# A change to a kernel

A Trainium2 kernel in Tile for eight cores. Each change is traced through the code before it is run; then its result is given, and at the end why.

## The inputs

From the reference program:

~~~python
D_MODEL = 1024
BATCH = 1
SEQ = 1024
DEPTH = 1
GRID_W = 64
CTX_LEN = 256
N_MOD = 6
EPS = 1e-6
NEG_INF = -1e30
HEAD_DIM = 64
NA_WIDTH = D_MODEL // 2
NA_HEADS = NA_WIDTH // HEAD_DIM
LRU_WIDTH = D_MODEL // 4
LRU_HEADS = 4
LRU_BLOCK = LRU_WIDTH // LRU_HEADS
SC_WIDTH = D_MODEL - NA_WIDTH - LRU_WIDTH
COL_Q = 0
COL_K = COL_Q + NA_WIDTH
COL_V = COL_K + NA_WIDTH
COL_RX = COL_V + NA_WIDTH
COL_RG = COL_RX + LRU_WIDTH
COL_SB = COL_RG + LRU_WIDTH
COL_SC = COL_SB + SC_WIDTH
COL_SX = COL_SC + SC_WIDTH
IN_WIDTH = COL_SX + SC_WIDTH
LRU_CONV = 4
LRU_CONV_LEFT = 2
RG_C = 8.0
SC_CONV = 3
SC_CONV_LEFT = 1
WIN_R = 8
WIN_C = 16
Q_COLS = 16
K_COLS = 32
N_EXPERTS = 16
N_GROUPS = 4
E_PER_GROUP = N_EXPERTS // N_GROUPS
TOP_K = 2
D_EXPERT = 512
kernel_name = 'hybrid_na_rglru_shortconv_moe_dit'
~~~

The reference program's inputs, by name, type and shape, before any split over the cores:

~~~text
x: bfloat16 [1, 1024, 1024]
c: bfloat16 [1, 1024]
ctx: bfloat16 [1, 256, 1024]
c_ctx: bfloat16 [1024]
w_ada: bfloat16 [1, 1024, 6144]
b_ada: bfloat16 [1, 6144]
norm_mix_g: bfloat16 [1, 1024]
w_in: bfloat16 [1, 1024, 2816]
lru_conv_w: bfloat16 [1, 4, 256]
lru_conv_b: bfloat16 [1, 256]
rg_w: bfloat16 [1, 2, 2, 4, 64, 64]
rg_b: bfloat16 [1, 2, 2, 256]
rg_lam: bfloat16 [1, 2, 256]
na_rpb: bfloat16 [1, 8, 15, 31]
sc_conv_w: bfloat16 [1, 3, 256]
sc_conv_b: bfloat16 [1, 256]
mix_out_g: bfloat16 [1, 1024]
w_out: bfloat16 [1, 1024, 1024]
norm_ffn_g: bfloat16 [1, 1024]
w_router: bfloat16 [1024, 16]
b_router: bfloat16 [16]
w_gate: bfloat16 [1, 16, 1024, 512]
w_up: bfloat16 [1, 16, 1024, 512]
w_down: bfloat16 [1, 16, 512, 1024]
final_g: bfloat16 [1024]
~~~

## The kernel

This version passes the check below. Parts that the changes do not touch are left out, as marked.

~~~python
import numpy as np
import ml_dtypes
import concourse.bass as bass
from concourse import mybir
A = mybir.AluOpType
F = mybir.ActivationFunctionType
X = mybir.AxisListType.X
bf = mybir.dt.bfloat16
f32 = mybir.dt.float32
ALL = ("core_a", "core_b", "hbm")
G8 = [list(range(8))]
CAP = 48
# ... lines 13 to 34 left out
KC0 = [0, 8, 24, 32]
COLCLS = [0, 1, 1, 2]
def _consts():
    b16 = lambda a: np.ascontiguousarray(a).astype(ml_dtypes.bfloat16)
    ident = np.eye(128)
# ... lines 40 to 49 left out
    pack = b16(np.concatenate([ident, upper, grp, iota, addi], axis=1))
    sel = np.zeros((8, 128, 64))
# ... lines 52 to 56 left out
    for rh in range(2):
        for cb in (0, 1, 3):
            m = np.full((8, 16, 12, 32), NEG)
            for r_ in range(8):
                row = rh * 8 + 7 - r_
                r0 = min(max(row - 4, 0), 8)
                for c_ in range(16):
                    col = cb * 16 + 15 - c_
                    c0 = min(max(col - 8, 0), 48)
                    for j in range(12):
                        kr = rh * 4 + j
                        if r0 <= kr < r0 + 8:
                            lo = c0 - KC0[cb]
# ... lines 70 to 72 left out
def kernel(tc, ins, outs):
    nc = tc.nc
    V, S, P, T, Y = nc.vector, nc.scalar, nc.gpsimd, nc.tensor, nc.sync
    pid = nc.sync.partition_id()
    pack_np, sel_np, masks_np = _consts()
    pack_d = nc.inline_tensor(pack_np, name="k_pack")
    sel_d = nc.inline_tensor(sel_np, name="k_sel")
    masks_d = nc.inline_tensor(masks_np, name="k_masks")
# ... lines 81 to 84 left out
    with tc.sbuf_pool(name="per", bufs=1) as per, tc.psum_pool(name="ps", bufs=2) as ps:
        def mm():
            return ps.tile([128, 512], f32, tag="mm", name="mm")
        def big():
            return ps.tile([128, 1024], f32, tag="s", name="s")
        def tt():
            return ps.tile([128, 1024], bf, tag="t", name="t")
        def tf():
            return ps.tile([128, 512], f32, tag="t", name="tf")
        x_sb = per.tile([128, 1024], bf, name="x_sb")
# ... lines 95 to 101 stand in the diff
        g5b = per.tile([128, 1024], bf, name="g5b")
        vT = per.tile([128, 64], f32, name="vT")
        mhalf = per.tile([128, 1], f32, name="mhalf")
        wrA = per.tile([128, 8, 16], f32, name="wrA")
        cb16 = per.tile([128, 16], f32, name="cb16")
        yr = per.tile([128, 8, 128], f32, name="yr")
        ident = pack[:, 0:128]
        upper = pack[:, 128:256]
# ... lines 110 to 112 left out
        V.memset(mhalf[:], -0.5)
        identf = per.tile([128, 128], f32, name="identf")
        with tc.sbuf_pool(name="ea", bufs=1) as ea:
            with tc.sbuf_pool(name="e0", bufs=1) as e0:
                ctx_sb = e0.tile([32, 1024], bf, name="ctx_sb")
                vr = e0.tile([64, 128], bf, name="vr")
                vr2 = e0.tile([16, 128], bf, name="vr2")
                wi_raw = e0.tile([128, 2816], bf, name="wi_raw")
                wa = e0.tile([128, 8, 768], bf, name="wa")
# ... lines 122 to 130 stand in the diff
                S.dma_start(out=vr[24:32, :], in_=ins["norm_mix_g"][0].rearrange("(a b) -> a b", b=128))
                S.dma_start(out=vr[32:40, :], in_=ins["norm_ffn_g"][0].rearrange("(a b) -> a b", b=128))
                og = ins["mix_out_g"][0]
# ... lines 134 to 165 stand in the diff
                V.tensor_copy(identf[:], ident)
                S.activation(junk[:], x_sb[:], F.Square, accum_out=ms[:, 0:1])
                S.activation(junk[0:32, :], ctx_sb[:], F.Square, accum_out=ms[0:32, 1:2])
                for (n, i) in ((128, 0), (32, 1)):
                    V.tensor_scalar(out=rs[0:n, i : i + 1], in0=ms[0:n, i : i + 1], scalar1=1 / 1024, scalar2=1e-6, op0=A.mult, op1=A.add)
                    P.tensor_tensor(out=rs[0:n, i : i + 1], in0=rs[0:n, i : i + 1], in1=mhalf[0:n, :], op=A.pow)
                pt = tt()
                pc = tt()
# ... lines 174 to 220 stand in the diff
                S.activation(th[:], vT[:, 0:16], F.Tanh, scale=0.5)
                V.tensor_scalar(out=th[:], in0=th[:], scalar1=1.0, scalar2=0.5, op0=A.add, op1=A.mult)
                V.tensor_tensor(out=condf[:], in0=th[:], in1=vT[:, 0:16], op=A.mult)
                V.tensor_copy(cond[:, 0, :], condf[:])
                V.tensor_tensor(out=cond[:, 1, :], in0=condf[:], in1=cond[:, 0, :], op=A.subtract)
                condv = cond[:].rearrange("p a (w k) -> p k a w", w=2)
                pm = mm()
                for m in range(6):
# ... lines 229 to 263 stand in the diff
                bu2 = ea.tile([128, 5], f32, name="bu2")
                for (n, c0, c1) in ((0, 0, 4), (64, 4, 5)):
                    V.tensor_copy(bu2[n:128, c0:c1], pb[n:128, 0:10].rearrange("p (i a) -> p a i", a=2)[:, 0, c0:c1])
                    V.tensor_tensor(out=bu[n:128, c0:c1], in0=bu2[n:128, c0:c1], in1=pb[n:128, 0:10].rearrange("p (i a) -> p a i", a=2)[:, 1, c0:c1], op=A.add)
                m48b = ea.tile([128, 24], bf, name="m48b")
                V.tensor_copy(m48b[:], m48[:, 0, 24:48])
                gfb = e0.tile([128, 1024], bf, name="gfb")
                Y.dma_start(out=gfb[:], in_=ins["norm_ffn_g"][0].partition_broadcast(128))
                for ci, (dst, lo) in enumerate(((g2b, 16), (shb2, 24), (afb, 32), (g5b, 40))):
                    pr = big()
                    for k in range(8):
                        if ci == 0:
                            T.matmul(pr[:, k * 128 : k * 128 + 128], lhsT=m48[:, 0, lo + k : lo + k + 1].to_broadcast([128, 128]), rhs=identf[:], start=True, stop=True)
                        else:
                            T.matmul(pr[:, k * 128 : k * 128 + 128], lhsT=m48b[:, lo - 24 + k : lo - 23 + k].to_broadcast([128, 128]), rhs=ident, start=True, stop=True)
                    for h in range(2):
                        o_ = slice(h * 512, h * 512 + 512)
                        if ci == 2:
                            V.scalar_tensor_tensor(out=afb[:, o_], in0=pr[:, o_], scalar=1.0, in1=gfb[:, o_], op0=A.add, op1=A.mult)
# ... lines 283 to 291 stand in the diff
                sb_ = e1.tile([32, 1024], f32, name="sb_")
                CX = e1.tile([32, 1026], f32, name="CX")
                ysend = e1.tile([128, 1024], f32, name="ysend")
                for t_, a, b in ((RXs, 0, 2), (RXs, 1026, 1027), (RXc, 0, 2), (RXc, 258, 259), (CX, 0, 1), (CX, 1025, 1026)):
                    P.memset(t_[:, a:b], 0.0)
                def proj(out, w, c0, c1, rhs):
                    for z in range(2):
                        for k in range(8):
                            T.matmul(out, lhsT=w[:, z, k, c0:c1], rhs=rhs(k), start=z == 0 and k == 0, stop=z == 1 and k == 7)
# ... lines 301 to 315 stand in the diff
                for i in (1, 0, 2):
                    for h in range(2):
                        t0 = h * 512
                        pu = mm()
                        proj(pu[:], wl, i * 128, i * 128 + 128, lambda k: xk(k)[:, h * 4 : h * 4 + 4, 0:128])
                        ut = wk.tile([128, 512], f32, name="ut")
                        V.tensor_tensor(
                            out=ut[:].rearrange("p (r t) -> p r t", t=128),
                            in0=pu[:].rearrange("p (r t) -> p r t", t=128),
                            in1=rsr[:, h * 4 : h * 4 + 4, 0:128],
# ... lines 326 to 368 stand in the diff
                rgw = e1.tile([128, 2, 2, 32], bf, name="rgw")
                for z in range(2):
                    for g in range(2):
                        Y.dma_start(out=rgw[z * 64 : z * 64 + 64, g], in_=ins["rg_w"][0].rearrange("d g h c e -> g (h c) d e")[g])
                hb = e1.tile([64, 2], f32, name="hb")
                V.tensor_scalar(out=hb[:], in0=v2[0:64, 5:7], scalar1=0.5, scalar2=None, op0=A.mult)
                sp = e1.tile([64, 4], f32, name="sp")
                lam = v2[0:64, 7:8]
# ... lines 377 to 417 left out
                hh = ti
                V.tensor_tensor_scan(hh[:], aa[:], bb[:], 0.0, A.mult, A.add)
                hr = bb[0:32, 0:1024]
                S.copy(hr, hh[32:64, 256:1280][:, ::-1])
                P.tensor_tensor(out=hr, in0=hr, in1=hh[0:32, 256:1280], op=A.add)
                V.tensor_tensor(out=ysend[64:96, :], in0=hr, in1=gel[:], op=A.mult)
                sc = e1.tile([32, 1024], f32, name="sc")
                V.tensor_scalar(out=sc[:], in0=CX[:, 0:1024], scalar1=v2[0:32, 8:9], scalar2=v2[0:32, 11:12], op0=A.mult, op1=A.add)
# ... lines 426 to 478 stand in the diff
            P.tensor_copy(wrf[:], wrb[:])
            af = ea.tile([128, 8], f32, name="af")
            V.scalar_tensor_tensor(out=af[:], in0=m48[:, 0, 32:40], scalar=1.0, in1=vT[:, 32:40], op0=A.add, op1=A.mult)
            P.tensor_tensor(out=wrA[:], in0=wrf[:], in1=af[:].unsqueeze(2).to_broadcast([128, 8, 16]), op=A.mult)
            brt = ea.tile([1, 16], bf, name="brt")
            Y.dma_start(out=brt[:], in_=ins["b_router"][:].unsqueeze(0))
            pcr = mm()
            for k in range(8):
                T.matmul(pcr[0:1, 0:16], lhsT=m48[:, 0, 24 + k : 25 + k], rhs=wrf[:, k, :], start=k == 0, stop=k == 7)
            crow = ea.tile([1, 16], f32, name="crow")
            V.tensor_tensor(out=crow[:], in0=pcr[0:1, 0:16], in1=brt[:], op=A.add)
            onesf = ea.tile([1, 128], f32, name="onesf")
            V.memset(onesf[:], 1.0)
            pcr2 = mm()
            T.matmul(pcr2[:, 0:16], lhsT=onesf[:], rhs=crow[:], start=True, stop=True)
# ... lines 494 to 505 stand in the diff
            V.tensor_tensor(out=y2[:], in0=yr[:], in1=yr[:], op=A.mult)
            pg = mm()
            for r in range(8):
                T.matmul(pg[:, 0:128], lhsT=grpf[:], rhs=y2[:, r, :], start=r == 0, stop=r == 7)
            rg = la.tile([128, 128], f32, name="rg")
            V.tensor_scalar(out=rg[:], in0=pg[:, 0:128], scalar1=1e-6, scalar2=None, op0=A.add)
            P.tensor_tensor(out=rg[:], in0=rg[:], in1=mhalf[:].to_broadcast([128, 128]), op=A.pow)
            yh = la.tile([128, 2, 8, 128], bf, name="yh")
# ... lines 514 to 522 left out
            x1 = la.tile([128, 1024], f32, name="x1")
            for h in range(2):
                o_ = slice(h * 512, h * 512 + 512)
# ... lines 526 to 577 left out
            xg = []
            for hf in range(2):
                xd = la.tile([128, 8, 4, 2 * CAP], bf, name=f"xd{hf}")
                for d4 in range(4):
# ... lines 582 to 585 left out
                    for h in range(2):
                        src = pd[:, h * 512 : h * 512 + 8 * CAP].rearrange("p (s f) -> p s f", s=4)
# ... lines 588 to 593 left out
                with tc.collective(replica_groups=G8, shared_outs=[xg_[:]], sems=1) as cc:
                    (recv,) = cc.sems
                    inc = cc.remote_dma_broadcast_einops(xg_[:], xd[:].rearrange("p s d f -> p s (d f)"), remote_sem=recv, rearrange="R p S f -> S p R f")
                    cc.wait_inc(recv, inc, acquire=[xg_[:]])
# ... lines 598 to 600 left out
            for j in range(2):
# ... lines 602 to 606 left out
                )
                for t in range(NSL):
                    i = j * NSL + t
                    T.transpose(pw[:, i * 128 : i * 128 + 128], Dw[:, j, t].rearrange("p r s -> p (r s)"), ident)
            Wt = la.tile([128, 2 * NSL, 128], bf, name="Wt")
            V.tensor_copy(Wt[:].rearrange("p a b -> p (a b)"), pw[:, 0 : 2 * NSL * 128])
            yg = []
            for j in range(2):
# ... lines 615 to 624 stand in the diff
                        out=hid[:, m].rearrange("p t r s -> p r t s"),
                        in0=sg[:].rearrange("p (r t s) -> p r t s", r=8, s=16),
                        in1=pgu[:, 512 : 512 + 8 * CAP].rearrange("p (r t s) -> p r t s", r=8, s=16),
                        op=A.mult,
                    )
                ye = la.tile([128, NSL, 1024], bf, name=f"ye{j}")
                for t in range(NSL):
                    for h in range(2):
# ... lines 633 to 640 left out
                with tc.collective(replica_groups=G8, shared_outs=[yg_[:]], sems=1) as cc:
                    (recv,) = cc.sems
                    inc = cc.remote_dma_broadcast_einops(
                        yg_[:].rearrange("p t d -> p (t d)"), ye[:].rearrange("p t d -> p (t d)"), remote_sem=recv, rearrange="R (S a) f -> S (R a) f"
                    )
                    cc.wait_inc(recv, inc, acquire=[yg_[:]])
                yg.append(yg_)
            pf = big()
            for h in range(2):
                for i in range(2 * NSL):
# ... lines 651 to 657 stand in the diff
            ob = la.tile([128, 1024], bf, name="ob")
            V.scalar_tensor_tensor(out=ob[:], in0=x2[:], scalar=st[:, 6:7], in1=fgb[:], op0=A.mult, op1=A.mult)
            oe = la.tile([128, 8, 1024], bf, name="oe")
            with tc.collective(replica_groups=G8, shared_outs=[oe[:]], sems=1) as cc:
                (recv,) = cc.sems
                inc = cc.remote_dma_broadcast_einops(oe[:], ob[:], remote_sem=recv, repeat="R p f -> S p R f")
                cc.wait_inc(recv, inc, acquire=[oe[:]])
            Y.dma_start(out=outs[0][0].rearrange("(r p) d -> p r d", p=128), in_=oe[:])
~~~

## The check

Each version is built for the chip and then run in the instruction-level simulator with its race detector on. The run must end, and the outputs must be finite and agree with the reference within bounds. A version can fail by a data race, a semaphore race, a deadlock, NaN or inf, wrong values, a read of memory that it has not written, or a refusal by the build. The simulator fills memory that was never written with NaN and refuses most reads of bytes that still belong to an earlier tile. Tile gives a tile its slot at its first write; tiles of one tag take their slots in the order in which the code first writes them, while other ready work may be reordered; a deadlock over slots is found when the kernel is built.

## Change 1, to the kernel above

~~~diff
--- before.py
+++ after.py
@@ -95,7 +95,7 @@
         pack = per.tile([128, pack_np.shape[1]], bf, name="pack")
         wo = per.tile([128, 8, 1024], bf, name="wo")
         wg = per.tile([128, 2, 8, 512], bf, name="wg")
-        wu = per.tile([128, 2, 8, 512], bf, name="wu")
+        wu0 = per.tile([128, 8, 512], bf, name="wu0")
         g2b = per.tile([128, 1024], f32, name="g2b")
         shb2 = per.tile([128, 1024], bf, name="shb2")
         afb = per.tile([128, 1024], bf, name="afb")
@@ -122,9 +122,14 @@
                 sel = ea.tile([128, 64], bf, name="sel")
                 P.memset(vr[:], 0.0)
                 P.memset(vr2[:], 0.0)
+                Y.dma_start(out=pack[:, 0:128], in_=pack_d[:, 0:128])
                 Y.dma_start(out=x_sb[:], in_=ins["x"][0])
                 Y.dma_start(out=ctx_sb[:], in_=ins["ctx"][0])
-                Y.dma_start(out=pack[:], in_=pack_d[:])
+                wav = ins["w_ada"][0].rearrange("(k p) n -> p k n", p=128)
+                Y.dma_start(out=wa[:, 0:4], in_=wav[:, 0:4])
+                Y.dma_start(out=wa[:, 4:8], in_=wav[:, 4:8])
+                Y.dma_start(out=wi_raw[:], in_=ins["w_in"][0])
+                Y.dma_start(out=pack[:, 128:], in_=pack_d[:, 128:])
                 S.dma_start(out=vr[0:8, :], in_=ins["c"][0].rearrange("(a b) -> a b", b=128))
                 S.dma_start(out=vr[8:16, :], in_=ins["c_ctx"][:].rearrange("(a b) -> a b", b=128))
                 S.dma_start(out=vr[16:22, :], in_=ins["b_ada"][0].rearrange("(a b) -> a b", b=128))
@@ -134,32 +139,6 @@
                 S.dma_start(out=vr[40:48, 0:64], in_=og[0:512].rearrange("(a b) -> a b", b=64))
                 S.dma_start(out=vr[40:48, 64:96], in_=og[512:768].rearrange("(a b) -> a b", b=32))
                 S.dma_start(out=vr[40:48, 96:128], in_=og[768:1024].rearrange("(a b) -> a b", b=32))
-                Y.dma_start(out=wi_raw[:], in_=ins["w_in"][0])
-                Y.dma_start(out=wa[:], in_=ins["w_ada"][0].rearrange("(k p) n -> p k n", p=128))
-                for z in (0, 64):
-                    P.dma_start(out=vr2[0:4, z : z + 64], in_=ins["lru_conv_w"][0])
-                    P.dma_start(out=vr2[4:5, z : z + 64], in_=ins["lru_conv_b"][:])
-                    P.dma_start(out=vr2[5:7, z : z + 64].rearrange("g (d c) -> g d c", d=2), in_=ins["rg_b"][0].rearrange("d g c -> g d c"))
-                    P.dma_start(out=vr2[7:8, z : z + 64].rearrange("g (d c) -> g d c", d=2), in_=ins["rg_lam"][:])
-                P.dma_start(out=vr2[8:11, 0:32], in_=ins["sc_conv_w"][0])
-                P.dma_start(out=vr2[11:12, 0:32], in_=ins["sc_conv_b"][:])
-                Y.dma_start(out=sel[:], in_=sel_d[bass.ds(pid, 1)].rearrange("a p f -> (a p) f"))
-                rb = e0.tile([1, 832], bf, name="rb")
-                V.memset(rb[:], 0.0)
-                Y.dma_start(out=rb[:, 160:640].rearrange("a (r c) -> a r c", c=32)[:, :, 0:31], in_=ins["na_rpb"][0])
-                rb_d = nc.dram_tensor("rb_d", [832], bf)
-                Y.dma_start(out=rb_d[:].unsqueeze(0), in_=rb[:])
-                mk = e0.tile([128, 6, 384], bf, name="mk")
-                tb = ea.tile([128, 6, 384], bf, name="tb")
-                Y.dma_start(out=mk[:], in_=masks_d[:])
-                for rh in range(2):
-                    for cc, off in enumerate((0, -8, -16)):
-                        base = 160 + 32 * (rh * 4 - rh * 8 + 7 - 7) + off + 15 - 15
-                        Y.dma_start(
-                            out=tb[:, rh * 3 + cc, :],
-                            in_=bass.AP(rb_d[:].tensor, base, [[32, 8], [1, 16], [1, 384]]),
-                        )
-                P.tensor_tensor(out=tb[:], in0=tb[:], in1=mk[:], op=A.add)
                 ms = ea.tile([128, 2], f32, name="ms")
                 rs = ea.tile([128, 2], f32, name="rs")
                 junk = e0.tile([128, 1024], bf, name="junk")
@@ -174,47 +153,18 @@
                 for k in range(8):
                     T.transpose(pt[:, k * 128 : k * 128 + 128], x_sb[:, k * 128 : k * 128 + 128], ident)
                     T.transpose(pc[:, k * 32 : k * 32 + 32], ctx_sb[:, k * 128 : k * 128 + 128], ident[0:32, 0:32])
-                xT = []
+                xs, xT = [], []
                 for h in range(2):
-                    xs = e0.tile([128, 4, 160], bf, name=f"xs{h}")
-                    V.tensor_copy(xs[:, :, 0:128], pt[:, h * 512 : h * 512 + 512].rearrange("p (k t) -> p k t", t=128))
-                    S.copy(xs[:, :, 128:160], pc[:, h * 128 : h * 128 + 128].rearrange("p (k t) -> p k t", t=32))
-                    xr = ea.tile([128, 8, 640], bf, name=f"xr{h}")
-                    with tc.collective(replica_groups=G8, shared_outs=[xr[:]], sems=1) as cc:
-                        (recv,) = cc.sems
-                        inc = cc.remote_dma_broadcast_einops(xr[:], xs[:].rearrange("p k t -> p (k t)"), remote_sem=recv, repeat="R p f -> S p R f")
-                        cc.wait_inc(recv, inc, acquire=[xr[:]])
-                    xT.append(xr)
-                prs = mm()
-                T.matmul(prs[:, 0:128], lhsT=rs[:, 0:1].to_broadcast([128, 128]), rhs=identf[:], start=True, stop=True)
-                T.matmul(prs[:, 128:160], lhsT=rs[0:32, 1:2].to_broadcast([32, 128]), rhs=identf[0:32, 0:32], start=True, stop=True)
-                rsb = e0.tile([128, 160], f32, name="rsb")
-                V.tensor_copy(rsb[:], prs[:, 0:160])
-                rsr = ea.tile([128, 8, 160], f32, name="rsr")
-                with tc.collective(replica_groups=G8, shared_outs=[rsr[:]], sems=1) as cc:
-                    (recv,) = cc.sems
-                    inc = cc.remote_dma_broadcast_einops(rsr[:], rsb[:], remote_sem=recv, repeat="R p f -> S p R f")
-                    cc.wait_inc(recv, inc, acquire=[rsr[:]])
+                    xs_ = e0.tile([128, 4, 160], bf, name=f"xs{h}")
+                    V.tensor_copy(xs_[:, :, 0:128], pt[:, h * 512 : h * 512 + 512].rearrange("p (k t) -> p k t", t=128))
+                    S.copy(xs_[:, :, 128:160], pc[:, h * 128 : h * 128 + 128].rearrange("p (k t) -> p k t", t=32))
+                    xs.append(xs_)
+                    xT.append(ea.tile([128, 8, 640], bf, name=f"xr{h}"))
                 def xk(k):
                     return xT[k // 4][:, :, (k % 4) * 160 : (k % 4) * 160 + 160]
-                ws = e0.tile([128, 8, 384], bf, name="ws")
-                V.tensor_copy(ws[:, :, 0:192].rearrange("p s (j c) -> p s j c", j=3), wi_raw[:, 0:1536].rearrange("p (j s c) -> p s j c", j=3, s=8))
-                V.tensor_copy(
-                    ws[:, :, 192:256].rearrange("p (h t) c -> p h t c", t=2),
-                    wi_raw[:, 1536:1792].rearrange("p (h c) -> p h c", c=64).unsqueeze(2).to_broadcast([128, 4, 2, 64]),
-                )
-                V.tensor_copy(ws[:, :, 256:384].rearrange("p s (j c) -> p s j c", j=4), wi_raw[:, 1792:2816].rearrange("p (j s c) -> p s j c", j=4, s=8))
-                wr = e0.tile([128, 8, 384], bf, name="wr")
-                with tc.collective(replica_groups=G8, shared_outs=[wr[:]], sems=1) as cc:
-                    (recv,) = cc.sems
-                    inc = cc.remote_dma_broadcast_einops(wr[:], ws[:], remote_sem=recv, rearrange="R p S f -> S p R f")
-                    cc.wait_inc(recv, inc, acquire=[wr[:]])
                 pv = tt()
                 T.transpose(pv[:, 0:64], vr[:], ident[0:64, 0:64])
-                T.transpose(pv[:, 64:80], vr2[:], ident[0:16, 0:16])
                 V.tensor_copy(vT[:], pv[:, 0:64])
-                v2 = ea.tile([128, 16], f32, name="v2")
-                V.tensor_copy(v2[:], pv[:, 64:80])
                 th = ea.tile([128, 16], f32, name="th")
                 condf = ea.tile([128, 16], f32, name="condf")
                 cond = ea.tile([128, 2, 16], bf, name="cond")
@@ -229,35 +179,87 @@
                     for k in range(8):
                         T.matmul(pm[:, 4 * m : 4 * m + 4], lhsT=wa[:, k, m * 128 : m * 128 + 128], rhs=condv[:, k], start=k == 0, stop=k == 7)
                 msend = ea.tile([128, 12], f32, name="msend")
-                V.tensor_copy(msend[:].rearrange("p (w m) -> p w m", w=2), pm[:, 0:24].rearrange("p (m a w) -> p a w m", a=2, w=2)[:, 0])
-                V.tensor_tensor(out=msend[:].rearrange("p (w m) -> p w m", w=2), in0=msend[:].rearrange("p (w m) -> p w m", w=2), in1=pm[:, 0:24].rearrange("p (m a w) -> p a w m", a=2, w=2)[:, 1], op=A.add)
-                V.tensor_tensor(
-                    out=msend[:].rearrange("p (w m) -> p w m", w=2),
-                    in0=msend[:].rearrange("p (w m) -> p w m", w=2),
-                    in1=vT[:, 16:22].unsqueeze(1).to_broadcast([128, 2, 6]),
-                    op=A.add,
+                mv = msend[:].rearrange("p (w m) -> p w m", w=2)
+                pmv = pm[:, 0:24].rearrange("p (m a w) -> p a w m", a=2, w=2)
+                V.tensor_tensor(out=mv, in0=pmv[:, 0], in1=vT[:, 16:22].unsqueeze(1).to_broadcast([128, 2, 6]), op=A.add)
+                V.tensor_tensor(out=mv, in0=mv, in1=pmv[:, 1], op=A.add)
+                ws = e0.tile([128, 8, 384], bf, name="ws")
+                for (o, lo) in ((0, 512), (64, 1024)):
+                    V.tensor_copy(ws[:, :, o : o + 64], wi_raw[:, lo : lo + 512].rearrange("p (s c) -> p s c", s=8))
+                S.activation(ws[:, :, 128:192], wi_raw[:, 0:512].rearrange("p (s c) -> p s c", s=8), F.Copy, scale=0.125)
+                S.copy(
+                    ws[:, :, 192:256].rearrange("p (h t) c -> p h t c", t=2),
+                    wi_raw[:, 1536:1792].rearrange("p (h c) -> p h c", c=64).unsqueeze(2).to_broadcast([128, 4, 2, 64]),
                 )
+                V.tensor_copy(ws[:, :, 256:384].rearrange("p s (j c) -> p s j c", j=4), wi_raw[:, 1792:2816].rearrange("p (j s c) -> p s j c", j=4, s=8))
+                wr = e0.tile([128, 8, 384], bf, name="wr")
                 mr = ea.tile([128, 8, 12], f32, name="mr")
-                with tc.collective(replica_groups=G8, shared_outs=[mr[:]], sems=1) as cc:
-                    (recv,) = cc.sems
-                    inc = cc.remote_dma_broadcast_einops(mr[:], msend[:], remote_sem=recv, repeat="R p f -> S p R f")
-                    cc.wait_inc(recv, inc, acquire=[mr[:]])
+                rsg = ea.tile([128, 8, 2], f32, name="rsg")
+                with tc.collective(replica_groups=G8, shared_outs=[xT[0][:], xT[1][:], wr[:], mr[:], rsg[:]], sems=5) as cc:
+                    AG = "R p f -> S p R f"
+                    i0 = cc.remote_dma_broadcast_einops(xT[0][:], xs[0][:].rearrange("p k t -> p (k t)"), remote_sem=cc.sems[0], repeat=AG)
+                    i1 = cc.remote_dma_broadcast_einops(rsg[:], rs[:], remote_sem=cc.sems[1], repeat=AG)
+                    i2 = cc.remote_dma_broadcast_einops(mr[:], msend[:], remote_sem=cc.sems[2], repeat=AG)
+                    i3 = cc.remote_dma_broadcast_einops(wr[:], ws[:], remote_sem=cc.sems[3], rearrange="R p S f -> S p R f")
+                    i4 = cc.remote_dma_broadcast_einops(xT[1][:], xs[1][:].rearrange("p k t -> p (k t)"), remote_sem=cc.sems[4], repeat=AG)
+                    cc.wait_inc(cc.sems[0], i0, acquire=[xT[0][:]])
+                    cc.wait_inc(cc.sems[1], i1, acquire=[rsg[:]])
+                    cc.wait_inc(cc.sems[2], i2, acquire=[mr[:]])
+                    cc.wait_inc(cc.sems[3], i3, acquire=[wr[:]])
+                    cc.wait_inc(cc.sems[4], i4, acquire=[xT[1][:]])
+                for z in (0, 64):
+                    Y.dma_start(out=vr2[0:4, z : z + 64], in_=ins["lru_conv_w"][0])
+                    Y.dma_start(out=vr2[4:5, z : z + 64], in_=ins["lru_conv_b"][:])
+                    Y.dma_start(out=vr2[5:7, z : z + 64].rearrange("g (d c) -> g d c", d=2), in_=ins["rg_b"][0].rearrange("d g c -> g d c"))
+                    Y.dma_start(out=vr2[7:8, z : z + 64].rearrange("g (d c) -> g d c", d=2), in_=ins["rg_lam"][:])
+                Y.dma_start(out=vr2[8:11, 0:32], in_=ins["sc_conv_w"][0])
+                Y.dma_start(out=vr2[11:12, 0:32], in_=ins["sc_conv_b"][:])
+                Y.dma_start(out=sel[:], in_=sel_d[bass.ds(pid, 1)].rearrange("a p f -> (a p) f"))
+                rb = e0.tile([1, 832], bf, name="rb")
+                V.memset(rb[:], 0.0)
+                Y.dma_start(out=rb[:, 160:640].rearrange("a (r c) -> a r c", c=32)[:, :, 0:31], in_=ins["na_rpb"][0])
+                rb_d = nc.dram_tensor("rb_d", [832], bf)
+                Y.dma_start(out=rb_d[:].unsqueeze(0), in_=rb[:])
+                mk = ea.tile([128, 6, 384], bf, name="mk")
+                tb = ea.tile([128, 6, 384], bf, name="tb")
+                Y.dma_start(out=mk[:], in_=masks_d[:])
+                for rh in range(2):
+                    for cc, off in enumerate((0, -8, -16)):
+                        base = 160 + 32 * (rh * 4 - rh * 8 + 7 - 7) + off + 15 - 15
+                        Y.dma_start(
+                            out=tb[:, rh * 3 + cc, :],
+                            in_=bass.AP(rb_d[:].tensor, base, [[32, 8], [1, 16], [1, 384]]),
+                        )
+                rsr = ea.tile([128, 8, 160], f32, name="rsr")
+                for h in range(2):
+                    prs = mm()
+                    for r in range(4):
+                        T.matmul(prs[:, r * 128 : r * 128 + 128], lhsT=rsg[:, h * 4 + r, 0:1].to_broadcast([128, 128]), rhs=identf[:], start=True, stop=True)
+                    S.copy(rsr[:, h * 4 : h * 4 + 4, 0:128], prs[:].rearrange("p (r t) -> p r t", t=128))
+                prs = mm()
+                for r in range(8):
+                    T.matmul(prs[:, r * 32 : r * 32 + 32], lhsT=rsg[0:32, r, 1:2].to_broadcast([32, 128]), rhs=identf[0:32, 0:32], start=True, stop=True)
+                S.copy(rsr[:, :, 128:160], prs[:, 0:256].rearrange("p (r t) -> p r t", t=32))
                 m48 = ea.tile([128, 2, 48], f32, name="m48")
                 V.tensor_copy(m48[:].rearrange("p w (r m) -> p r w m", r=8), mr[:].rearrange("p r (w m) -> p r w m", w=2))
+                pv = tt()
+                T.transpose(pv[:, 0:16], vr2[:], ident[0:16, 0:16])
+                v2 = ea.tile([128, 16], f32, name="v2")
+                V.tensor_copy(v2[:], pv[:, 0:16])
                 am = ea.tile([128, 2, 8], f32, name="am")
                 shb = ea.tile([128, 2, 8, 2], bf, name="shb")
                 V.scalar_tensor_tensor(out=am[:], in0=m48[:, :, 8:16], scalar=1.0, in1=vT[:, 24:32].unsqueeze(1).to_broadcast([128, 2, 8]), op0=A.add, op1=A.mult)
                 V.tensor_copy(shb[:, :, :, 0], m48[:, :, 0:8])
                 V.tensor_tensor(out=shb[:, :, :, 1], in0=m48[:, :, 0:8], in1=shb[:, :, :, 0], op=A.subtract)
                 wl = ea.tile([128, 2, 8, 384], bf, name="wl")
-                wc = ea.tile([128, 2, 8, 192], bf, name="wc")
+                wc = ea.tile([128, 2, 8, 256], bf, name="wc")
                 for k in range(8):
-                    S.activation(wc[:, 0, k, :], wr[:, k, 64:256], F.Copy, scale=am[:, 1, k : k + 1])
-                    V.scalar_tensor_tensor(out=wc[:, 1, k, :], in0=wr[:, k, 64:256], scalar=am[:, 1, k : k + 1], in1=wc[:, 0, k, :], op0=A.mult, op1=A.subtract)
+                    S.activation(wc[:, 0, k, :], wr[:, k, 0:256], F.Copy, scale=am[:, 1, k : k + 1])
+                    V.scalar_tensor_tensor(out=wc[:, 1, k, :], in0=wr[:, k, 0:256], scalar=am[:, 1, k : k + 1], in1=wc[:, 0, k, :], op0=A.mult, op1=A.subtract)
                     S.activation(wl[:, 0, k, :], wr[:, k, :], F.Copy, scale=am[:, 0, k : k + 1])
                     V.scalar_tensor_tensor(out=wl[:, 1, k, :], in0=wr[:, k, :], scalar=am[:, 0, k : k + 1], in1=wl[:, 0, k, :], op0=A.mult, op1=A.subtract)
                 pb = mm()
-                for i, (lo, n, w) in enumerate(((0, 128, 0), (128, 128, 0), (256, 128, 0), (64, 128, 1), (192, 64, 1))):
+                for i, (lo, n, w) in enumerate(((0, 128, 0), (128, 128, 0), (256, 128, 0), (0, 128, 1), (192, 64, 1))):
                     for k in range(8):
                         T.matmul(pb[128 - n : 128, 2 * i : 2 * i + 2], lhsT=wr[:, k, lo : lo + n], rhs=shb[:, w, k, :], start=k == 0, stop=k == 7)
                 bu = ea.tile([128, 5], f32, name="bu")
@@ -283,9 +285,16 @@
                         else:
                             S.copy(dst[:, o_], pr[:, o_])
             with tc.sbuf_pool(name="e1", bufs=1, reuse_waits="tile") as e1, tc.sbuf_pool(name="wk", bufs=2, reuse_waits="tile") as wk:
-                QT = e1.tile([64, 8, 128], f32, name="QT")
-                KT = e1.tile([64, 1280], f32, name="KT")
-                VT = e1.tile([64, 1280], f32, name="VT")
+                Qhh = e1.tile([128, 8, 128], bf, name="Qhh")
+                Qlo = e1.tile([64, 8, 128], bf, name="Qlo")
+                Kst = e1.tile([128, 1280], bf, name="Kst")
+                KW = e1.tile([128, 4, 16, 32], bf, name="KW")
+                VW = e1.tile([64, 4, 16, 32], f32, name="VW")
+                VTc = e1.tile([64, 256], f32, name="VTc")
+                ones = e1.tile([128, 128], bf, name="ones")
+                VO = e1.tile([128, 18, 128], f32, name="VO")
+                P.memset(ones[:], 1.0)
+                P.memset(VO[:, :, 64:128], 1.0)
                 RXs = e1.tile([128, 1027], bf, name="RXs")
                 RXc = e1.tile([128, 259], bf, name="RXc")
                 gel = e1.tile([32, 1024], f32, name="gel")
@@ -301,15 +310,18 @@
                 def split(dst, src, bias):
                     S.activation(dst[64:128], src, F.Identity, bias=bias)
                     V.scalar_tensor_tensor(out=dst[0:64], in0=src, scalar=bias, in1=dst[64:128], op0=A.add, op1=A.subtract)
+                def ksplit(t0, n, ut, bias):
+                    S.activation(Kst[0:64, t0 : t0 + n], ut[0:64, 0:n], F.Identity, bias=bias)
+                    V.scalar_tensor_tensor(out=Kst[64:128, t0 : t0 + n], in0=ut[0:64, 0:n], scalar=bias, in1=Kst[0:64, t0 : t0 + n], op0=A.add, op1=A.subtract)
                 rsc = rsr[:, :, 128:160]
                 pu = mm()
                 proj(pu[:, 0:256], wc, 0, 128, lambda k: xk(k)[:, :, 128:160])
                 ut = wk.tile([128, 512], f32, name="ut")
                 V.tensor_tensor(out=ut[:, 0:256].rearrange("p (r t) -> p r t", t=32), in0=pu[:, 0:256].rearrange("p (r t) -> p r t", t=32), in1=rsc, op=A.mult)
-                S.activation(KT[:, 1024:1280], ut[0:64, 0:256], F.Identity, bias=bu[0:64, 3:4])
-                P.tensor_scalar(out=VT[:, 1024:1280], in0=ut[64:128, 0:256], scalar1=bu[64:128, 3:4], scalar2=None, op0=A.add)
+                ksplit(1024, 256, ut, bu[0:64, 3:4])
+                P.tensor_scalar(out=VTc[:], in0=ut[64:128, 0:256], scalar1=bu[64:128, 3:4], scalar2=None, op0=A.add)
                 pu = mm()
-                proj(pu[64:128, 0:256], wc, 128, 192, lambda k: xk(k)[:, :, 128:160])
+                proj(pu[64:128, 0:256], wc, 192, 256, lambda k: xk(k)[:, :, 128:160])
                 ut = wk.tile([128, 512], f32, name="ut")
                 V.tensor_tensor(out=ut[64:128, 0:256].rearrange("p (r t) -> p r t", t=32), in0=pu[64:128, 0:256].rearrange("p (r t) -> p r t", t=32), in1=rsc[64:128], op=A.mult)
                 split(RXc[:, 2:258], ut[64:128, 0:256], bu[64:128, 4:5])
@@ -326,43 +338,42 @@
                             op=A.mult,
                         )
                         bi = bu[:, i : i + 1]
-                        if i == 0:
+                        if i == 1:
+                            qv = lambda t_: t_[0:64, h * 4 : h * 4 + 4, :][:, :, ::-1].rearrange("p b (r c) -> p r b c", c=16)
+                            uq = ut[0:64, :].rearrange("p (r b c) -> p r b c", r=8, b=4)
+                            S.activation(qv(Qhh), uq, F.Identity, bias=bi[0:64])
                             for cb in range(4):
-                                V.tensor_scalar(
-                                    out=QT[:, h * 4 + cb, :][:, ::-1].rearrange("p (r c) -> p r c", c=16),
-                                    in0=ut[0:64, :].rearrange("p (r c) -> p r c", c=64)[:, :, cb * 16 : cb * 16 + 16],
-                                    scalar1=bi[0:64],
-                                    scalar2=0.125,
+                                rv = lambda t_: t_[0:64, h * 4 + cb, :][:, ::-1].rearrange("p (r c) -> p r c", c=16)
+                                V.scalar_tensor_tensor(out=rv(Qlo), in0=uq[:, :, cb, :], scalar=bi[0:64], in1=rv(Qhh), op0=A.add, op1=A.subtract)
+                            P.tensor_copy(Qhh[64:128, h * 4 : h * 4 + 4, :], Qhh[0:64, h * 4 : h * 4 + 4, :])
+                            split(RXs[:, 2 + t0 : 514 + t0], ut[64:128, :], bi[64:128])
+                        elif i == 0:
+                            ksplit(t0, 512, ut, bi[0:64])
+                            for cb in range(4):
+                                P.tensor_scalar(
+                                    out=VW[:, cb, h * 8 : h * 8 + 8, :],
+                                    in0=ut[64:128, :].rearrange("p (r c) -> p r c", c=64)[:, :, KC0[cb] : KC0[cb] + 32],
+                                    scalar1=bi[64:128],
+                                    scalar2=None,
                                     op0=A.add,
-                                    op1=A.mult,
                                 )
-                            S.activation(KT[:, t0 : t0 + 512], ut[64:128, :], F.Identity, bias=bi[64:128])
-                        elif i == 1:
-                            P.tensor_scalar(out=VT[:, t0 : t0 + 512], in0=ut[0:64, :], scalar1=bi[0:64], scalar2=None, op0=A.add)
-                            split(RXs[:, 2 + t0 : 514 + t0], ut[64:128, :], bi[64:128])
                         else:
                             S.activation(gel[:, t0 : t0 + 512], ut[0:32, :], F.Gelu_apprx_tanh, bias=bi[0:32])
                             P.tensor_scalar(out=sb_[:, t0 : t0 + 512], in0=ut[32:64, :], scalar1=bi[32:64], scalar2=None, op0=A.add)
                             scs = e1.tile([128, 512], f32, name="scs")
                             S.activation(scs[96:128, :], ut[64:96, :], F.Identity, bias=bi[64:96])
                             V.scalar_tensor_tensor(out=CX[:, 1 + t0 : 513 + t0], in0=ut[96:128, :], scalar=bi[96:128], in1=scs[96:128, :], op0=A.add, op1=A.mult)
-                Vl = e1.tile([128, 16, 64], f32, name="Vl")
-                Vc = e1.tile([128, 2, 64], f32, name="Vc")
-                VTg = VT[:, 0:1024].rearrange("p (r c) -> p r c", c=64)
-                for hf in range(2):
+                for g3 in range(5):
                     pv1 = tf()
-                    for i_ in range(8):
-                        i = hf * 8 + i_
-                        cb, g = i // 4, i % 4
-                        if g == 0:
-                            VW = wk.tile([64, 16, 32], f32, name="VW")
-                            P.tensor_copy(VW[:], VTg[:, :, KC0[cb] : KC0[cb] + 32])
-                        T.transpose(pv1[:, i_ * 64 : i_ * 64 + 64], VW[:, g * 4 : g * 4 + 4, :].rearrange("p r c -> p (r c)"), identf[0:64, 0:64])
-                    V.tensor_copy(Vl[:, hf * 8 : hf * 8 + 8, :].rearrange("p a b -> p (a b)"), pv1[:])
-                pv2 = tf()
-                for i in range(2):
-                    T.transpose(pv2[:, i * 64 : i * 64 + 64], VT[:, 1024 + i * 128 : 1152 + i * 128], identf[0:64, 0:64])
-                V.tensor_copy(Vc[:].rearrange("p a b -> p (a b)"), pv2[:, 0:128])
+                    n8 = 4 if g3 < 4 else 2
+                    for i_ in range(n8):
+                        src = VW[:, g3, i_ * 4 : i_ * 4 + 4, :].rearrange("p r c -> p (r c)") if g3 < 4 else VTc[:, i_ * 128 : i_ * 128 + 128]
+                        T.transpose(pv1[:, i_ * 64 : i_ * 64 + 64], src, identf[0:64, 0:64])
+                    V.tensor_copy(VO[:, g3 * 4 : g3 * 4 + n8, 0:64], pv1[:, 0 : n8 * 64].rearrange("p (a b) -> p a b", b=64))
+                Kg = Kst[:, 0:1024].rearrange("p (r c) -> p r c", c=64)
+                for cb in range(4):
+                    P.tensor_copy(KW[:, cb], Kg[:, :, KC0[cb] : KC0[cb] + 32])
+                V.tensor_tensor(out=tb[:], in0=tb[:], in1=mk[:], op=A.add)
                 diag = e1.tile([128, 4, 128], bf, name="diag")
                 for k in range(4):
                     P.tensor_scalar(out=diag[:, k, :], in0=addi, scalar1=v2[:, k : k + 1], scalar2=None, op0=A.mult)
@@ -426,53 +437,70 @@
                 for k in (1, 2):
                     V.scalar_tensor_tensor(out=sc[:], in0=CX[:, k : k + 1024], scalar=v2[0:32, 8 + k : 9 + k], in1=sc[:], op0=A.mult, op1=A.add)
                 V.tensor_tensor(out=ysend[96:128, :], in0=sc[:], in1=sb_[:], op=A.mult)
-                KTg = KT[:, 0:1024].rearrange("p (r c) -> p r c", c=64)
-                yn = e1.tile([128, 8, 64], f32, name="yn")
-                for rh in range(2):
-                    for cb in range(4):
-                        q = QT[:, rh * 4 + cb, :]
-                        s = big()
-                        T.matmul(s[:, 0:384], lhsT=q, rhs=KTg[:, rh * 4 : rh * 4 + 12, KC0[cb] : KC0[cb] + 32], start=True, stop=False)
-                        T.matmul(s[:, 0:384], lhsT=ident, rhs=tb[:, rh * 3 + COLCLS[cb], :], start=False, stop=True)
-                        T.matmul(s[:, 384:512], lhsT=q, rhs=KT[:, 1024:1152], start=True, stop=True)
-                        T.matmul(s[:, 512:640], lhsT=q, rhs=KT[:, 1152:1280], start=True, stop=True)
-                        nm = wk.tile([128, 1], f32, name="nm")
-                        sm = wk.tile([128, 1], f32, name="sm")
-                        V.tensor_reduce(out=nm[:], in_=s[:, 0:640], axis=X, op=A.max, negate=True)
-                        pp = wk.tile([128, 640], f32, name="pp")
-                        S.activation(pp[:], s[:, 0:640], F.Exp, bias=nm[:], accum_out=sm[:])
-                        V.reciprocal(sm[:], sm[:])
-                        pT = tf()
-                        pT2 = mm()
-                        pTs = wk.tile([128, 640], f32, name="pTs")
-                        for b in range(5):
-                            d_ = pT[:, b * 128 : b * 128 + 128] if b < 4 else pT2[:, 0:128]
-                            T.transpose(d_, pp[:, b * 128 : b * 128 + 128], identf[:])
-                        V.tensor_copy(pTs[:, 0:512], pT[:])
-                        S.copy(pTs[:, 512:640], pT2[:, 0:128])
-                        y = mm()
-                        for b in range(5):
-                            v_ = Vl[:, cb * 4 + rh + b, :] if b < 3 else Vc[:, b - 3, :]
-                            T.matmul(y[:, 0:64], lhsT=pTs[:, b * 128 : b * 128 + 128], rhs=v_, start=b == 0, stop=b == 4)
-                        V.tensor_scalar(out=yn[:, rh * 4 + cb, :], in0=y[:, 0:64], scalar1=sm[:], scalar2=None, op0=A.mult)
-                pY = big()
+                def scores(i):
+                    rh, cb = i // 4, i % 4
+                    s = big()
+                    win = Kg[:, rh * 4 : rh * 4 + 12, KC0[cb] : KC0[cb] + 32]
+                    T.matmul(s[:, 0:384], lhsT=Qhh[:, i, :], rhs=win, start=True, stop=False)
+                    T.matmul(s[:, 0:384], lhsT=Qlo[:, i, :], rhs=win[0:64], start=False, stop=False)
+                    T.matmul(s[:, 0:384], lhsT=ident, rhs=tb[:, rh * 3 + COLCLS[cb], :], start=False, stop=True)
+                    for o in (384, 512):
+                        T.matmul(s[:, o : o + 128], lhsT=Qhh[:, i, :], rhs=Kst[:, 640 + o : 768 + o], start=True, stop=False)
+                        T.matmul(s[:, o : o + 128], lhsT=Qlo[:, i, :], rhs=Kst[0:64, 640 + o : 768 + o], start=False, stop=True)
+                    nm = wk.tile([128, 1], f32, name="nm")
+                    V.tensor_reduce(out=nm[:], in_=s[:, 0:640], axis=X, op=A.max, negate=True)
+                    dg = wk.tile([128, 128], bf, name="dg")
+                    V.tensor_scalar(out=dg[:], in0=ident, scalar1=nm[:], scalar2=None, op0=A.mult)
+                    return dg
+                def attend(i, dg, yp):
+                    rh, cb = i // 4, i % 4
+                    s = big()
+                    T.matmul(s[:, 0:512], lhsT=ones[:], rhs=dg[:].unsqueeze(1).to_broadcast([128, 4, 128]), start=True, stop=False)
+                    T.matmul(s[:, 512:640], lhsT=ones[:], rhs=dg[:], start=True, stop=False)
+                    for b in range(5):
+                        kb = KW[:, cb, (rh + b) * 4 : (rh + b) * 4 + 4, :].rearrange("p r c -> p (r c)") if b < 3 else Kst[:, 640 + b * 128 : 768 + b * 128]
+                        o_ = s[:, b * 128 : b * 128 + 128]
+                        T.matmul(o_, lhsT=kb, rhs=Qhh[:, i, :], start=False, stop=False)
+                        T.matmul(o_, lhsT=kb[0:64], rhs=Qlo[:, i, :], start=False, stop=b >= 3)
+                        if b < 3:
+                            T.matmul(o_, lhsT=tb[:, rh * 3 + COLCLS[cb], b * 128 : b * 128 + 128], rhs=ident, start=False, stop=True)
+                    pT = wk.tile([128, 640], f32, name="pT")
+                    S.activation(pT[:], s[:, 0:640], F.Exp)
+                    for b in range(5):
+                        v_ = VO[:, cb * 4 + rh + b, :] if b < 3 else VO[:, 13 + b, :]
+                        T.matmul(yp[:, cb * 128 : cb * 128 + 128], lhsT=v_, rhs=pT[:, b * 128 : b * 128 + 128], start=b == 0, stop=b == 4)
+                dgs = [scores(0)]
                 for i in range(8):
-                    T.transpose(pY[0:64, i * 128 : i * 128 + 128], yn[:, i, :], identf[:])
-                for rh in range(2):
-                    V.tensor_copy(
-                        ysend[0:64, rh * 512 : rh * 512 + 512].rearrange("p (r b c) -> p b r c", r=8, b=4),
-                        pY[0:64, rh * 512 : rh * 512 + 512].rearrange("p (b x) -> p b x", b=4)[:, :, ::-1].rearrange("p b (r c) -> p b r c", c=16),
-                    )
+                    if i % 4 == 0:
+                        yp = mm()
+                    if i < 7:
+                        dgs.append(scores(i + 1))
+                    attend(i, dgs[i], yp)
+                    if i % 4 == 3:
+                        rh = i // 4
+                        rc = wk.tile([64, 512], f32, name="rc")
+                        V.reciprocal(rc[:], yp[64:128, :])
+                        V.tensor_tensor(
+                            out=ysend[0:64, rh * 512 : rh * 512 + 512].rearrange("p (r b c) -> p b r c", r=8, b=4),
+                            in0=yp[0:64, :].rearrange("p (b x) -> p b x", b=4)[:, :, ::-1].rearrange("p b (r c) -> p b r c", c=16),
+                            in1=rc[:].rearrange("p (b x) -> p b x", b=4)[:, :, ::-1].rearrange("p b (r c) -> p b r c", c=16),
+                            op=A.mult,
+                        )
                 dbg("d_ysend", ysend[:], [128, 1024], f32)
                 with tc.collective(replica_groups=G8, shared_outs=[yr[:]], sems=1) as cc:
                     (recv,) = cc.sems
                     inc = cc.remote_dma_broadcast_einops(yr[:], ysend[:], remote_sem=recv, rearrange="R p (S f) -> S p R f")
                     cc.wait_inc(recv, inc, acquire=[yr[:]])
+            V.tensor_copy(wo[:, 0, 0:1], bu[:, 0:1])
+            V.tensor_copy(wu0[:, 0, 0:1], bu[:, 0:1])
+            for j in range(2):
+                V.tensor_copy(wg[:, j, 0, 0:1], bu[:, 0:1])
             for (a, n, lo) in ((0, 64, 0), (64, 32, 512), (96, 32, 768)):
                 Y.dma_start(out=wo[a : a + n], in_=ins["w_out"][0, lo : lo + 8 * n].rearrange("(r p) d -> p r d", p=n))
             for j in range(2):
                 Y.dma_start(out=wg[:, j], in_=ins["w_gate"][0, j].rearrange("(k p) n -> p k n", p=128))
-                Y.dma_start(out=wu[:, j], in_=ins["w_up"][0, j].rearrange("(k p) n -> p k n", p=128))
+                if j == 0:
+                    Y.dma_start(out=wu0[:], in_=ins["w_up"][0, 0].rearrange("(k p) n -> p k n", p=128))
             wrb = ea.tile([128, 8, 16], bf, name="wrb")
             wrf = ea.tile([128, 8, 16], f32, name="wrf")
             Y.dma_start(out=wrb[:], in_=ins["w_router"][:].rearrange("(k p) e -> p k e", p=128))
@@ -494,12 +522,12 @@
             V.tensor_copy(cb16[:], pcr2[:, 0:16])
         with tc.sbuf_pool(name="la", bufs=1, reuse_waits="tile") as la, tc.sbuf_pool(name="lw", bufs=2, reuse_waits="tile") as lw:
             wd = la.tile([128, 8, 1024], bf, name="wd")
+            wu1 = la.tile([128, 8, 512], bf, name="wu1")
+            Y.dma_start(out=wu1[:], in_=ins["w_up"][0, 1].rearrange("(k p) n -> p k n", p=128))
             fgb = la.tile([128, 1024], bf, name="fgb")
             for j in range(2):
                 Y.dma_start(out=wd[:, 4 * j : 4 * j + 4], in_=ins["w_down"][0, j].rearrange("(k p) n -> p k n", p=128))
             Y.dma_start(out=fgb[:], in_=ins["final_g"][:].partition_broadcast(128))
-            for r in range(8):
-                P.tensor_tensor(out=wd[:, r, :], in0=wd[:, r, :], in1=g5b[:], op=A.mult)
             y2 = la.tile([128, 8, 128], f32, name="y2")
             grpf = la.tile([128, 128], f32, name="grpf")
             P.tensor_copy(grpf[:], grp)
@@ -615,10 +643,10 @@
                 hid = la.tile([128, 4, NSL, 8, 16], bf, name=f"hid{j}")
                 for m in range(4):
                     pgu = big()
-                    for w_, o in ((wg, 0), (wu, 512)):
+                    for w_, o in ((wg[:, j], 0), ((wu0, wu1)[j], 512)):
                         for k in range(8):
                             d0 = (k % 4) * 2 * CAP + j * CAP
-                            T.matmul(pgu[:, o : o + 8 * CAP], lhsT=w_[:, j, k, m * 128 : m * 128 + 128], rhs=xg[k // 4][:, :, d0 : d0 + CAP], start=k == 0, stop=k == 7)
+                            T.matmul(pgu[:, o : o + 8 * CAP], lhsT=w_[:, k, m * 128 : m * 128 + 128], rhs=xg[k // 4][:, :, d0 : d0 + CAP], start=k == 0, stop=k == 7)
                     sg = lw.tile([128, 8 * CAP], bf, name="sg")
                     S.activation(sg[:], pgu[:, 0 : 8 * CAP], F.Silu)
                     V.tensor_tensor(
@@ -651,7 +679,9 @@
                     T.matmul(pf[:, h * 512 : h * 512 + 512], lhsT=Wt[:, i, :], rhs=yg[i // NSL][:, i % NSL, h * 512 : h * 512 + 512], start=i == 0, stop=i == 2 * NSL - 1)
             x2 = la.tile([128, 1024], f32, name="x2")
             for h in range(2):
-                V.tensor_tensor(out=x2[:, h * 512 : h * 512 + 512], in0=pf[:, h * 512 : h * 512 + 512], in1=x1[:, h * 512 : h * 512 + 512], op=A.add)
+                o_ = slice(h * 512, h * 512 + 512)
+                V.tensor_tensor(out=x2[:, o_], in0=pf[:, o_], in1=g5b[:, o_], op=A.mult)
+                V.tensor_tensor(out=x2[:, o_], in0=x2[:, o_], in1=x1[:, o_], op=A.add)
             S.activation(jk[:], x2[:], F.Square, accum_out=st[:, 5:6])
             V.tensor_scalar(out=st[:, 6:7], in0=st[:, 5:6], scalar1=1 / 1024, scalar2=1e-6, op0=A.mult, op1=A.add)
             P.tensor_tensor(out=st[:, 6:7], in0=st[:, 6:7], in1=mhalf[:], op=A.pow)
~~~

### Trace

1. The hunks in diff order.
   - `per`: `wu` [128,2,8,512] becomes `wu0` [128,8,512].
   - Load order changes: `pack` is split at column 128 and `wa` is split in two. The small `vr2`, `sel`, `rb`, `mk` and `tb` loads move after the collective, and the `vr2` DMAs move from `P` to `Y`.
   - Five exchanges (x halves, `rs`, `msend`, `ws`) become one collective with five semaphores. `rsg` replaces the exchanged `rsb`, and `rsr` is rebuilt by matmul.
   - `ws` columns become K, V, Q/8, RX, rest. `wc` grows to 256 columns.
   - Attention: Q and K are split into bf16 high and low parts, `VO` carries ones, and scores are computed twice (`scores`, `attend`). PSUM tags `s`, `mm` and `t` are used.
   - One-column writes are placed before the weight DMAs. `wu1` moves to `la`. `g5b` is applied at the end.

2. `wu0` and `wu1`. `((wu0, wu1)[j], 512)` with `w_[:, k, ...]` gives [128,128] for both j, and `wg[:, j]` has the same shape. Each is loaded by its own `w_up` DMA. The one-column copies read `bu[:, 0:1]`, which the n=0 pass of the `bu` loop writes on all 128 partitions. The later DMAs overwrite those columns, and Tile tracks that write-after-write.

3. Early loads. Are columns 128 onward of `pack` read before their load? `ident` uses 0:128, which comes first; `addi` is used later, and Tile orders it on the second DMA. `vr2` is memset in full, then loaded, and its transpose now stands after those loads in `pv[:, 0:16]`. This closes on `v2` being copied from those 16 columns.

4. `msend`. Each `V.tensor_tensor` has one PSUM input (`pmv[:, 0]`, then `pmv[:, 1]`) and one SBUF input. That respects the one-PSUM-input limit stated by the Trainium skill's PSUM page.

5. Column layout. `wl` at i=0 covers 0:128, K on `ut[0:64]` and V on `ut[64:128]`. i=1 covers Q and RX, i=2 is unchanged. The context uses `wc` 0:128 for K and V and 192:256 for RX. The bias list `(0, 128, 1), (192, 64, 1)` matches. Q's 0.125 sits in `ws`, so its bias is scaled as well, and a power of two is exact in bf16.

6. The collective's sources. `xs[h]` is written at 0:128 and 128:160 of 160. `ws` covers 0:64, 64:128, 128:192, 192:256 and 256:384 of 384. `msend` is written whole.
   `rs` is the remaining source: `i1 = cc.remote_dma_broadcast_einops(rsg[:], rs[:], ...)` reads all [128,2]. Who writes column 1? The loop `for (n, i) in ((128, 0), (32, 1))` writes `rs[0:128, 0:1]` and then `rs[0:32, 1:2]`, and the `P` power repeats those ranges. The printed lines run from `rs = ea.tile([128, 2]...)` through `junk` directly to `V.tensor_copy(identf...)`, with no memset of `rs` between.

7. So `rs[32:128, 1]`, 96 partitions of 4 bytes, is unwritten when the DMA reads it. Before the change the only reads were `rs[:, 0:1]` and `rs[0:32, 1:2]`, both written. Do the NaN bytes reach arithmetic? `rsg[:, h * 4 + r, 0:1]` and `rsg[0:32, r, 1:2]` avoid them, so the outputs need not turn NaN. The read itself remains: a copy of never-written memory to eight cores. Whether a DMA read is refused as a compute read would be is not shown.

8. `rsr`. For h=0, r runs 0 to 3 at columns 0, 128, 256, 384, so 512 columns are written and copied. The context pass fills 8×32 = 256 and reads 256. This part holds.

9. Q, K and V. `ksplit` writes `Kst[0:64]` high and `Kst[64:128]` low, and its two SBUF inputs start at partition 0. `Qhh` holds Q-high in both halves, so `Qhh`·`Kst` plus `Qlo`·`Kst[0:64]` drops only low×low. `VW` is written for rows 0–7 and 8–15. `VO` index for rh=1, cb=3, b=2 is 15; b=3 and 4 give 16 and 17, and group g3=4 fills exactly those two. The ones half comes from the memset of columns 64:128.

10. `attend` accumulation. Is the bias lost when the bits are cleared? `s[:, 0:512]` with start=True clears bank 0 and sets all 512 columns. By the written bits alone, the block matmuls, which use start=False, add, and 512:640 does the same in the next bank. In `yp`, each cb group starts with start=True and clears bits only; the previous group is already finished and, by that same page, its data stays. The bf16 rounding of `nm` cancels, because numerator and ones-denominator share the exponentials.

11. Slots. Tag `s` takes two banks times two slots. The order is scores0, scores1, attend0, scores2, attend1. Each third allocation waits on reads that earlier lines issue: scores0's reduce, then scores1's. `dg2` takes `dg0`'s slot after attend0. `yp` is written at i=0 and i=4, with no other `mm` between. No cycle appears.

12. Tail and space. `pf` times `g5b`, then plus `x1`, equals the earlier scaling of `wd`. During `e1` the change is −8 KiB (`per`), +8.25 KiB (`e1`), −4.5 KiB (`wk`), +4.5 KiB (`mk`) and +2 KiB (`wc`), about +2.3 KiB. The total cannot be formed, since allocations are left out.

13. Forecast. Layout and slots close. A certain fault is the broadcast of `rs[:]`, whose second column has 96 partitions nobody wrote. It is met at the first exchange on every schedule, and under the check a version can fail by a read of memory that it has not written. The main doubt is that the bytes are never consumed, in which case a plain copy might go unnoticed.

Verdict before the run: it reads memory that it has not written, or goes out of bounds (chance of passing: 40 in 100).

### Result

The version read memory that it had not written, or went out of bounds.

~~~text
concourse.bass_interp.WorkerFailure: Worker process crashed during simulation: 1 (exit code 1), 5 (exit code 1), 7 (exit code 1)
Worker 1 raised RuntimeError: Attempt to read data for sbuf tensor rs_148 (id: 28) accessed memory that's partially uninitialized
(The other workers' errors are in this exception's `raised`, and on stderr.)
~~~

## Why change 1 failed

Another version passed the same check. Against the failing version:

~~~diff
--- before.py
+++ after.py
@@ -121,6 +121,8 @@
                 wa = e0.tile([128, 8, 768], bf, name="wa")
                 sel = ea.tile([128, 64], bf, name="sel")
                 P.memset(vr[:], 0.0)
+                rs = ea.tile([128, 2], f32, name="rs")
+                V.memset(rs[:], 0.0)
                 P.memset(vr2[:], 0.0)
                 Y.dma_start(out=pack[:, 0:128], in_=pack_d[:, 0:128])
                 Y.dma_start(out=x_sb[:], in_=ins["x"][0])
@@ -140,7 +142,6 @@
                 S.dma_start(out=vr[40:48, 64:96], in_=og[512:768].rearrange("(a b) -> a b", b=32))
                 S.dma_start(out=vr[40:48, 96:128], in_=og[768:1024].rearrange("(a b) -> a b", b=32))
                 ms = ea.tile([128, 2], f32, name="ms")
-                rs = ea.tile([128, 2], f32, name="rs")
                 junk = e0.tile([128, 1024], bf, name="junk")
                 V.tensor_copy(identf[:], ident)
                 S.activation(junk[:], x_sb[:], F.Square, accum_out=ms[:, 0:1])
@@ -455,15 +456,14 @@
                 def attend(i, dg, yp):
                     rh, cb = i // 4, i % 4
                     s = big()
-                    T.matmul(s[:, 0:512], lhsT=ones[:], rhs=dg[:].unsqueeze(1).to_broadcast([128, 4, 128]), start=True, stop=False)
-                    T.matmul(s[:, 512:640], lhsT=ones[:], rhs=dg[:], start=True, stop=False)
                     for b in range(5):
                         kb = KW[:, cb, (rh + b) * 4 : (rh + b) * 4 + 4, :].rearrange("p r c -> p (r c)") if b < 3 else Kst[:, 640 + b * 128 : 768 + b * 128]
                         o_ = s[:, b * 128 : b * 128 + 128]
-                        T.matmul(o_, lhsT=kb, rhs=Qhh[:, i, :], start=False, stop=False)
-                        T.matmul(o_, lhsT=kb[0:64], rhs=Qlo[:, i, :], start=False, stop=b >= 3)
+                        T.matmul(o_, lhsT=kb, rhs=Qhh[:, i, :], start=True, stop=False)
+                        T.matmul(o_, lhsT=kb[0:64], rhs=Qlo[:, i, :], start=False, stop=False)
                         if b < 3:
-                            T.matmul(o_, lhsT=tb[:, rh * 3 + COLCLS[cb], b * 128 : b * 128 + 128], rhs=ident, start=False, stop=True)
+                            T.matmul(o_, lhsT=tb[:, rh * 3 + COLCLS[cb], b * 128 : b * 128 + 128], rhs=ident, start=False, stop=False)
+                        T.matmul(o_, lhsT=ones[:], rhs=dg[:], start=False, stop=True)
                     pT = wk.tile([128, 640], f32, name="pT")
                     S.activation(pT[:], s[:, 0:640], F.Exp)
                     for b in range(5):
~~~

The message names `rs_148` and "partially uninitialized", but no instruction. The reader is `cc.remote_dma_broadcast_einops(rsg[:], rs[:], ...)`: every other printed read of `rs` covers only written parts, and the left-out lines are the same in the kernel that passed with those parts unwritten.

`rs` is [128, 2] f32. The loop `for (n, i) in ((128, 0), (32, 1))` writes `rs[0:128, 0:1]` and `rs[0:32, 1:2]`, and the `P` power covers the same ranges. Partitions 32 to 127 of column 1, 96 elements of 4 bytes, have no writer. The broadcast reads all 128 × 2. The rule, from the check and the message, is that the read of bytes never written by a broadcast like this one (`repeat=`) is refused, even when the transfer merely copies them.

The kernel before the change sent `rsb`, which was fully written, and read `rs` only as `rs[:, 0:1]` and `rs[0:32, 1:2]`.

The repair moves the `rs` tile up and adds `V.memset(rs[:], 0.0)`; the loop then overwrites the parts that matter. This truly initialises the source, so the read is cured, though the 96 values were never used.

By the code a chip would not be harmed. Stale bytes would land in `rsg[32:128, r, 1]`, while the matmuls read `rsg[:, h * 4 + r, 0:1]` and `rsg[0:32, r, 1:2]`. No chip run shows it.

The trace in hindsight. The forecast was right. Steps 6 and 7 decided it: the source is read whole, and 96 partitions of its second column have no writer. The recount agrees: 128 − 32 = 96; −8 + 8.25 − 4.5 + 4.5 + 2 = 2.25 KiB, stated as about 2.3; the last `VO` indices are 15, 16 and 17. The result settles the doubt of step 7: the partly unwritten source is refused although nothing uses the bytes. Step 12's total rested on left-out allocations. The `attend` order that step 10 closed was not reached by the failing run and is changed in the passing version, so these two runs do not test it.

To carry over. When a change sends a small tile whole to other cores instead of an expanded copy, compare the range that the transfer reads with the union of the ranges written, partition by partition, even where the receiver ignores the rest.
